# A change to a kernel

A Trainium2 kernel in raw Bass. Each change is traced through the code before it is run; then its result is given, and at the end why.

## The inputs

From the reference program:

~~~python
D_MODEL = 1024
BATCH = 1
SEQ = 1024
DEPTH = 1
CTX_LEN = 256
GRID_W = 64
EPS = 1e-6
N_MOD = 6
A_WIDTH = D_MODEL
A_GROUPS = 8
A_GROUP_DIM = A_WIDTH // A_GROUPS
A_CHUNK = 128
B_HEADS = 4
B_DK = D_MODEL // 2 // B_HEADS
B_DV = D_MODEL // B_HEADS
B_QK_WIDTH = B_HEADS * B_DK
B_V_WIDTH = B_HEADS * B_DV
GATE_RANK = 16
GATE_TEMP = 16.0
GLA_CHUNK = 64
D_FF = ((8 * D_MODEL // 3 + 255) // 256) * 256
IN_SIZES = (A_WIDTH, A_WIDTH, B_QK_WIDTH, B_QK_WIDTH, B_V_WIDTH, B_V_WIDTH,
            GATE_RANK, GATE_RANK, D_MODEL, D_MODEL)
_first_inputs = first_inputs
_narrow_inputs = first_inputs
LRU_WIDTH = D_MODEL
LRU_HEADS = 16
LRU_BLOCK = LRU_WIDTH // LRU_HEADS
CONV_WIDTH = 4
CONV_LEFT = 2
RGLRU_C = 8.0
N_DIR = 2
N_HEADS = 16
N_KV_HEADS = 4
HEAD_DIM = 64
GROUP = N_HEADS // N_KV_HEADS
WINDOW = 128
BLOCK = 128
D_FF_2 = ((8 * D_MODEL // 3 + 255) // 256) * 256
N_BRANCH = 2
Q_W = N_HEADS * HEAD_DIM
KV_W = N_KV_HEADS * HEAD_DIM
NEG_INF = -1e30
def setup_inputs(seed=0):
    out = dict(first_inputs(seed))
    for name, value in second_inputs(seed + 1).items():
        if name != "x":
            out[name + "_2"] = value
    return out
def setup_inputs(seed=0):
    import zlib
    import numpy as np
    out = dict(_drawn_inputs(seed))
    spreads = {}
    factors = {'b_alpha_f': 7.525,
     'b_alpha_b': 5.873,
     'b_gate_2': 33.739,
     'lru_ba_2': 61.502,
     'lru_bx_2': 42.102,
     'attn_sink_2': 8.0}
    for name, (base, spread) in spreads.items():
        noise = np.random.default_rng([zlib.crc32(name.encode()), seed]).standard_normal(out[name].shape)
        drawn = base * np.exp(spread * noise) if base else spread * noise
        out[name] = __import__('jax').numpy.asarray(drawn.astype(out[name].dtype))
    for name, factor in factors.items():
        out[name] = (out[name] * factor).astype(out[name].dtype)
    return out
~~~

## The kernel

This version passes the check below. Parts that the changes do not touch are left out, as marked.

~~~python
from contextlib import ExitStack
import numpy as np
import concourse.bass as bass
from concourse import mybir
F = mybir.dt.float32
R = mybir.dt.float32r
I32 = mybir.dt.int32
# ... lines 8 to 13 stand in the diff
EPS = 1e-6
NW = 4
NS = 2
NT = 4
# ... lines 18 to 23 stand in the diff
                continue
            if isinstance(t, list):
                self.wait(*t)
            elif self.seen.get(t[0], 0) < t[1]:
                self.seen[t[0]] = t[1]
                self.eng.wait_ge(self.sems(t[0]), t[1])
# ... lines 30 to 39 stand in the diff
        self.eng, self.n = eng, n
    def __call__(self, key, out, in_, *tokens):
        self.eng.wait(*tokens)
        self.n[key] = self.n.get(key, 0) + 16
        self.eng.eng.dma_start(out, in_).then_inc(self.eng.sems(key), 16)
        return (key, self.n[key])
def weight_order():
    order = [("al", 0)]
# ... lines 48 to 63 left out
    order = []
# ... lines 65 to 70 left out
def program(nc, D, out):
    top = ExitStack()
    with top:
# ... lines 74 to 78 left out
        PE, AC, DV, PO, SP = (Engine(n, e, sems) for n, e in (("pe", nc.tensor), ("ac", nc.scalar), ("dv", nc.vector), ("po", nc.gpsimd), ("sp", nc.sync)))
        dma = Dma(SP, {})
        dma_out = Dma(PO, dma.n)
        cnt = [0]
        def alloc(stack, shape, dt, name="t"):
            cnt[0] += 1
            return stack.enter_context(nc.sbuf_tensor(f"s_{name}{cnt[0]}", shape, dt))
        def A(shape, dt, name="t"):
            return alloc(top, shape, dt, name)
        def scratch(name, shape):
            return nc.dram_tensor("d_" + name, shape, F, kind="Internal").ap()
        XH = A([128, 8, T], R, "xh")
        XL = A([128, 8, T], R, "xl")
        WH = A([128, NW, 1024], R, "wh")
        WL = A([128, NW, 1024], R, "wl")
        WS = A([128, NS, 1024], F, "ws")
        RES = A([128, 8, T], F, "res")
        TMP = A([128, NT, 512], F, "tmp")
        ACC = A([128, T], F, "acc")
        RB = A([128, T], F, "rb")
        ident = A([128, 128], F, "ident")
        ones = A([128, 128], F, "ones")
        MOD = A([128, 48], F, "mod")
        MODC = A([128, 16], F, "modc")
        VEC = A([128, 240], F, "vec")
# ... lines 104 to 109 stand in the diff
        t_id = dma("ident", ident[:], D["ident"])
        t_ones = DV.do(lambda e: e.memset(ones[:], 1.0))
        t_eps = DV.do(lambda e: e.memset(eps[:], EPS))
        V = {}
        at = 0
        for name, n in VECTORS:
            V[name] = at
            at += n
# ... lines 118 to 128 stand in the diff
        def wload_to(n):
            while state["loaded"] < min(n, len(order)):
                i = state["loaded"]
                name, m = order[i]
                src = D["W" + name][m]
                cols = src.shape[1]
# ... lines 135 to 141 stand in the diff
                cols = D["W" + order[i][0]][order[i][1]].shape[1]
                hi, lo, src = WH[:, w, 0:cols], WL[:, w, 0:cols], WS[:, s, 0:cols]
                t1 = AC.do(lambda e: e.activation(hi, src, ACT.Copy), wload[i], wfree.get(i - NW))
                t2 = DV.do(lambda e: e.tensor_tensor(lo, src, hi.bitcast(F), ALU.subtract), wload[i], t1)
                wsplit[i] = [t1, t2]
                state["split"] += 1
        def wget(name, m):
            i = state["next"]
# ... lines 150 to 173 stand in the diff
                    w = i % NW
                    o = B[b][0:M, 0:n]
                    wh, wl = WH[:, w, k * M:(k + 1) * M], WL[:, w, k * M:(k + 1) * M]
                    if k == 0:
                        PE.wait(bfree[b], wsplit[i])
                    PE.quiet(lambda e: e.matmul(o, wh, xh, start=(k == 0), stop=False))
                    PE.quiet(lambda e: e.matmul(o, wh, xl, start=False, stop=False))
                    f = (lambda e: e.matmul(o, wl, xh, start=False, stop=(k == 7)))
                    if k < 7:
                        PE.quiet(f)
                    else:
                        out.append((b, PE.do(f)))
            return out
        def product(i, half, **kw):
            return products([i], half, **kw)[0]
        def split_to(hi, lo, src, *tokens):
            t1 = AC.do(lambda e: e.activation(hi, src, ACT.Copy), *tokens)
            t2 = DV.do(lambda e: e.tensor_tensor(lo, src, hi.bitcast(F), ALU.subtract), t1, *tokens)
            return [t1, t2]
        later = []
        def run_later():
            todo, later[:] = later[:], []
            for f in todo:
# ... lines 197 to 203 stand in the diff
        def store(s, dst, src, name, *tokens):
            t = dma_out(f"so{s}", dst, src, *tokens)
            ring["free"][s] = t
# ... lines 207 to 240 stand in the diff
                    t2 = AC.do(lambda e: e.activation(h, q, ACT.Copy), t1, free)
                if todo:
                    todo()
                def todo(s=s, q=q, h=h, l=l, k=k, t2=t2):
                    if shift:
                        t3 = DV.do(lambda e: e.scalar_tensor_tensor(out=l, in0=q, scalar=shift(k), in1=h.bitcast(F), op0=ALU.add, op1=ALU.subtract), t2, free)
                    else:
                        t3 = DV.do(lambda e: e.tensor_tensor(l, q, h.bitcast(F), ALU.subtract), t2, free)
# ... lines 249 to 254 stand in the diff
        pc = ExitStack()
        CH = alloc(pc, [128, 8, TC], R, "ch")
        CL = alloc(pc, [128, 8, TC], R, "cl")
        p0 = ExitStack()
# ... lines 259 to 265 stand in the diff
        tad = [None, None]
        tx = [None] * 8
        tacc = [None, None]
        txc = dma("xc", XC[:], D["ctxT"])
        for k in range(8):
            t = dma(f"ad{k % 2}", AD[:, k % 2, :], D["ada"][k], tad[k % 2])
            tx[k] = dma(f"x{k}", RES[:, k, :], D["xT"][k])
# ... lines 273 to 278 left out
        tc_ = None
        for k in range(8):
            s, fr = take()
            q, x = TMP[:, s, 0:TC], XC[:, k, :]
            if k == 0:
                tc_ = AC.do(lambda e: e.activation(RB[:, 0:TC], x, ACT.Square), txc)
            else:
                t1 = AC.do(lambda e: e.activation(q, x, ACT.Square), txc, fr)
                tc_ = DV.do(lambda e: e.tensor_tensor(RB[:, 0:TC], RB[:, 0:TC], q, ALU.add), t1, tc_)
# ... lines 288 to 302 left out
        bada = VEC[:, V["b_ada"]:V["b_ada"] + 16]
        t_m1 = DV.do(lambda e: e.tensor_tensor(MOD[:, 0:16], mp[:, 0, :], bada, ALU.add), t, t_vec)
        t_m2 = DV.do(lambda e: e.tensor_tensor(MODC[:, 0:16], mp[:, 1, :], bada, ALU.add))
        bfree[0] = t_m2
# ... lines 307 to 325 stand in the diff
        dV = scratch("v", [10, 128, 1024])
        dVm = scratch("vm", [8, 128, 1024])
        dU = scratch("u", [8, 128, T])
# ... lines 329 to 334 left out
        banks["use"] = [0, 1, 2]
        def parts(ctx):
            p = [(TC, 0, 512, (XH, XL), None), (TC + 512, 1, 512, (XH, XL), None)]
# ... lines 338 to 343 stand in the diff
        LG = alloc(p1, [128, 2, 2, 512], F, "lg")
        cmask = alloc(p1, [128, 512], F, "cmask")
        cb = alloc(p1, [128, 1024], F, "cb")
        aw = alloc(p1, [128, 1024], F, "aw")
        t_wal = dma("wal", WA0[:], D["walpha"])
        t_cm = dma("cmask", cmask[:], D["cmask"])
        t_cb = dma("cb", cb[:], D["crow"])
        t_cb = AC.do(lambda e: e.activation(cb[:, :], cb[:, :], ACT.Silu), t_cb)
        t1 = AC.do(lambda e: e.activation(WAL[:, :, :], WA0[:, :, :], ACT.Copy), t_wal)
# ... lines 353 to 369 left out
        def project(name, m, ctx, put):
            i = wget(name, m)
            for col, h, n, X, tok in parts(ctx):
                b, t = product(i, h, X=X, n=n, tok=tok)
                run_later()
                put(m, col, n, B[b][:, 0:n], b, t)
                yield
            wdone(i, t)
        def put_plain(dst, name, off, scale=1.0):
            def put(m, col, n, ps, b, t):
                s, fr = take()
                o = TMP[:, s, 0:n]
                t2 = AC.do(lambda e: e.activation(o, ps, ACT.Copy, scale=scale), t, fr)
                bfree[b] = t2
                store(s, dst[m][:, col - off:col - off + n], o, (name, m), t2)
            return put
        def put_turned(dst, name, off, tbank):
            def put(m, col, n, ps, b, t):
                q = vf["i"] % 4
                vf["i"] += 1
                o = VF[q][:, 0:n]
                t2 = AC.do(lambda e: e.activation(o, ps, ACT.Copy), t, vf["free"][q])
                bfree[b] = t2
                def go():
                    vf["free"][q] = turned(o, n, col - off, m, dst, name, t2, tbank)
                later.append(go)
            return put
        def run(g):
            for _ in g:
                pass
        def beside(fill, work, rate, due=0.0):
            for _ in fill:
                due += rate
                while due >= 1:
                    due -= 1
                    next(work, 0)
                yield
# ... lines 407 to 429 stand in the diff
            for d in range(2):
                for h in range(4):
                    for col, n, ta in tal:
# ... lines 433 to 437 left out
                        bias = vec("b_al", 4 * d + h)
                        g0, g1 = LG[:, q, 0, 0:n], LG[:, q, 1, 0:n]
                        ps = B[b][:, 0:n]
# ... lines 441 to 443 left out
                        t3 = AC.do(lambda e: e.activation(g0, g0, ACT.Exp, scale=-1.0), t1)
# ... lines 445 to 465 left out
        def side():
            a, b = decays(), mods()
            for _ in range(60):
                next(a, 0)
                next(b, 0)
                yield
        run(beside(projections(), side(), 1))
        run_later()
# ... lines 474 to 479 stand in the diff
        TB, AB, KB, VB = 2, 3, 4, 5
        OB = [6, 7]
        gb, gk, gq = S2([128, 4, 128], F, "gb"), S2([128, 4, 128], F, "gk"), S2([128, 4, 128], F, "gq")
        gv = S2([128, 1024], F, "gv")
        ee_, ki_, ks_, kT_ = (S2([128, 4, 128], F, "e"), S2([128, 4, 128], F, "ki"), S2([128, 4, 128], F, "ks"), S2([128, 4, 128], F, "kt"))
        att = S2([128, 4, 128], F, "att")
# ... lines 486 to 494 left out
        def gla(d, pair, ctx):
            col = pair * 128
            fr = g_free[d]
            b, k, q, v, ee, ki, ks, kT, EB, EP = (x[d] for x in (gb, gk, gq, gv, ee_, ki_, ks_, kT_, EB_, EP_))
            tb = dma(f"gb{d}", b[:], dB[d][:, :, col:col + 128].rearrange("h p t -> p h t"), written[f"b{d}"], fr.get("b"))
# ... lines 500 to 611 left out
        def fill(names):
            table = {"v": (dVm, "vm"), "u": (dU, "u"), "r": (dR, "r"), "ga": (dGA, "ga"), "gb": (dGB, "gb")}
            for n in names:
                dst, key = table[n]
                put = put_turned(dst, key, TC, TB) if n == "v" else put_plain(dst, key, TC)
                for m in range(8):
                    yield from project(n, m, False, put)
        run(beside(fill(["v", "u", "r"]), in_turn(direction(0), direction(1), 2), 102 / 48))
# ... lines 620 to 625 stand in the diff
        lg = S3([128, 2, 1024], F, "lng")
        bs = S3([128, 1024], F, "bs")
        wsp = S3([128, 1024], F, "wsp")
# ... lines 629 to 635 left out
        def mlp():
# ... lines 637 to 706 left out
            for half in range(2):
                for m in range(8):
                    q = j % 3
                    j += 1
                    tu = dma(f"ld{q}", ld[:, q, :], dR[m][:, half * 512:half * 512 + 512], written[("r", m)], ldf[q])
# ... lines 712 to 719 left out
                    tg = AC.do(lambda e: e.activation(ld[:, q, :], ld[:, q, :], ACT.Silu), tu)
                    s, fr = take()
                    o = TMP[:, s, :]
                    t1 = DV.do(lambda e: e.scalar_tensor_tensor(out=o, in0=B[bk][:, :], scalar=vec("gn", m), in1=ld[:, q, :], op0=ALU.mult, op1=ALU.mult), t, tg, fr)
                    bfree[bk] = t1
                    ldf[q] = t1
                    store(s, dBo[m][:, half * 512:half * 512 + 512], o, ("bo", m), t1)
                    yield
            mt["oT"] = t
        run(beside(fill(["ga", "gb"]), mlp(), 56 / 30))
# ... lines 730 to 735 stand in the diff
        FH = alloc(p4, [128, 4, T], R, "fh")
        FL = alloc(p4, [128, 4, T], R, "fl")
        lqs = {"i": 0, "free": [None] * NQ}
        def fetch(src, name, *tokens):
# ... lines 740 to 753 left out
        def pairs(name, after, then=None):
            for p in range(4):
                ws = [wget(name, 2 * p), wget(name, 2 * p + 1)]
# ... lines 757 to 767 left out
        def gated(gate, key, add, toks):
            def after(m, h, b, t):
                q, tl = fetch(gate[m][:, h * 512:h * 512 + 512], key)
                y = RES[:, m, h * 512:h * 512 + 512]
                g = lq[:, q, :]
                ts = AC.do(lambda e: e.activation(g, g, ACT.Sigmoid), tl)
                if not add:
                    t1 = DV.do(lambda e: e.tensor_tensor(y, B[b][:, :], g, ALU.mult), t, ts, mt["oT"])
                    bfree[b] = t1
                else:
                    t0 = DV.do(lambda e: e.tensor_tensor(g, B[b][:, :], g, ALU.mult), t, ts)
                    bfree[b] = t0
                    t1 = DV.do(lambda e: e.tensor_tensor(y, y, g, ALU.add), t0)
                lqs["free"][q] = t1
                toks[(m, h)] = t1
# ... lines 783 to 794 left out
        def residual(gain, xsrc, key, tr, tacc):
            def after(m, h, b, t):
                q, tl = fetch(xsrc[m][:, h * 512:h * 512 + 512], key)
                y = RES[:, m, h * 512:h * 512 + 512]
                t1 = DV.do(lambda e: e.scalar_tensor_tensor(out=y, in0=B[b][:, :], scalar=gain(m), in1=lq[:, q, :], op0=ALU.mult, op1=ALU.add), t, tl, ygone.get((m, h)))
# ... lines 800 to 847 stand in the diff
                ws = [wget(two, t) for t in g]
                for h in range(2):
                    for m in range(8):
                        b = bank()
                        o = B[b][:, :]
                        for x, (i, tt) in enumerate(zip(ws, g)):
# ... lines 854 to 859 left out
                            if x < 1:
                                PE.quiet(f)
                            else:
                                t = PE.do(f)
                        y = RES[:, m, h * 512:h * 512 + 512]
# ... lines 865 to 927 stand in the diff
        dZ1 = scratch("z1", [8, 128, T])
        dM = scratch("mg", [8, 128, T])
        dQ2 = scratch("q2", [8, 128, T])
# ... lines 931 to 936 stand in the diff
        Rg = [RES[:, 2, :], RES[:, 3, :]]
        Ig = [RES[:, 4, :], RES[:, 5, :]]
        UP = S5([128, T + 3], F, "up")
        UH = S5([128, T], R, "uh")
        UL = S5([128, T], R, "ul")
        GL = S5([128, T], F, "gl")
        Z0 = S5([128, T], F, "z0")
        BD = S5([128, 512], F, "bd")
# ... lines 945 to 951 left out
        t1 = AC.do(lambda e: e.activation(s1, lam, ACT.Abs))
        t1 = AC.do(lambda e: e.activation(s1, s1, ACT.Exp, scale=-1.0), t1)
        t1 = AC.do(lambda e: e.activation(s1, s1, ACT.Ln, bias=ones[:, 0:1]), t1)
        t2 = DV.do(lambda e: e.tensor_scalar(s2, lam, -1.0, 0.0, ALU.mult, ALU.max))
        t2 = DV.do(lambda e: e.tensor_tensor(s2, s2, s1, ALU.add), t1, t2)
        t_spl = DV.do(lambda e: e.tensor_scalar(SPL[:, :], s2, -8.0, None, ALU.mult), t2)
# ... lines 958 to 964 stand in the diff
        def conv(m):
            UC = UCs[m % 2]
            tu = dma("up", UP[:, 2:T + 2], dU2[m], written[("u2", m)], fr.get("UP"), t_up)
            tb = dma("bd", BD[:], D["lruw"][m], fr.get("BD"))
# ... lines 969 to 981 left out
        def lru_tile(m):
            UC = UCs[m % 2]
            tuc, tbs, tsp = cv[m]
            tg = dma("gl", GL[:], dG2[m], written[("g2", m)], fr.get("GL"))
# ... lines 986 to 1051 left out
        def lru():
            yield from conv(0)
            yield
            for m in range(8):
# ... lines 1056 to 1062 left out
                while live:
                    live = next(front, 0) is None
                    live2 = next(back, 0) is None
# ... lines 1066 to 1084 stand in the diff
                yield from project("g2", m, False, pg)
                yield from project("z0", m, False, pz0)
            for m in range(2):
                yield from project("k2", m, False, put_plain(dK2, "k2", TC))
            for m in range(2):
                yield from project("v2", m, False, put_turned(dV2, "v2", TC, 2))
            for m in range(4):
                yield from project("q2", m, False, put_plain(dQ2, "q2", TC, scale=0.125))
            for m in range(4):
                yield from project("z1", m, False, put_tanh)
        vf["free"] = [xtok[0][7] + xtok[1][7]] * 4
        run(beside(fill_b(), lru(), 80 / 64))
# ... lines 1097 to 1102 stand in the diff
        K2 = S6([128, 2, T], R, "k2")
        QS = [S6([128, 4, 128], R, "qs") for _ in range(3)]
        PT = [S6([128, 4, 3, 128], F, "pt") for _ in range(2)]
        PR = [RES[:, 0:2, :].rearrange("p a t -> p (a t)")[:, 0:1536].rearrange("p (h s) -> p h s", h=4), S6([128, 4, 384], F, "pr"), S6([128, 4, 384], F, "pr")]
        Vt = RES[:, 3:6, :].rearrange("p a t -> p (a t)").rearrange("p (c q f) -> p c q f", c=8, q=2)
        QD = [ACC[:, 0:512].rearrange("p (h t) -> p h t", h=4), ACC[:, 512:1024].rearrange("p (h t) -> p h t", h=4),
              RB[:, 0:512].rearrange("p (h t) -> p h t", h=4)]
        KD = [RES[:, 7, :], RES[:, 2, :]]
# ... lines 1111 to 1118 left out
        one = {}
        units = [(pair, blk, kv) for pair in range(2) for blk in range(8) for kv in range(2)]
        def key_load(pair, x):
            src = dK2[pair][64 * x:64 * x + 64, :]
# ... lines 1123 to 1276 left out
        for q in range(2):
            for x in range(2):
                tV.append(dma(f"vt{q}{x}", Vt[:, :, q, 128 * x:128 * x + 64], dV2[:, :, 128 * q + 64 * x:128 * q + 64 * x + 64].rearrange("c p f -> p c f"), written["v2"], t_v0))
        one["sb"] = 0
        run(beside(fill_c(), attention(), 1, -1))
# ... lines 1282 to 1287 stand in the diff
        FL = alloc(p4, [128, 4, T], R, "fl")
        lqs["free"] = [None] * NQ
        banks["use"] = list(range(8))
        for h in range(2):
            load_split(dY, "y", h, pe_now())
# ... lines 1293 to 1307 stand in the diff
        p4.close()
VECTORS = [("b_ada", 48), ("n1", 8), ("n2", 8), ("b_al", 8), ("gn", 8), ("nm2", 8), ("lam", 16), ("lba", 16), ("lbx", 16),
           ("cw", 32), ("cb", 8), ("bg", 16), ("sink", 16), ("nf2", 8), ("nfin", 8), ("fin1", 8)]
assert sum(n for _, n in VECTORS) <= 240
def layout(x, c, ctx, c_ctx, w_ada, b_ada, norm1_g, w_in, ln_v_g, ln_v_b, w_spatial, b_spatial,
# ... lines 1313 to 1324 left out
    D = {}
# ... lines 1326 to 1363 left out
    bg = b_gate_2[0].reshape(2, 1024)[:, perm]
# ... lines 1365 to 1396 left out
~~~

## The check

Each version is built for the chip and then run in the instruction-level simulator with its race detector on. The run must end, and the outputs must be finite and agree with the reference within bounds. A version can fail by a data race, a semaphore race, a deadlock, NaN or inf, wrong values, a read of memory that it has not written, or a refusal by the build. The simulator fills memory that was never written with NaN and refuses most reads of bytes that still belong to an earlier tile. The race detector takes semaphore waits and drains, with what follows from them, as order. Queue order serves between TensorE's matmuls and transposes, except in the row-tile case below; on another engine it does not order a compute instruction's write after an earlier compute instruction's read, whatever the distance. It also counts as data races, when nothing orders them, two engines on one PSUM bank and 32-partition quadrant, reads included; two matmuls from different row tiles of one tiling mode into one bank and quadrant; and two Pool instructions in which different Q7 cores both read or both write the same 16 partitions, the cores being counted from each operand's start partition. A wait on an engine's compute instruction covers its earlier compute instructions. Most reads of SBUF or PSUM bytes last written under another tensor's name are refused, padding included.

## Change 1, to the kernel above

~~~diff
--- before.py
+++ after.py
@@ -8,6 +8,7 @@
 ALU = mybir.AluOpType
 ACT = mybir.ActivationFunctionType
 AX = mybir.AxisListType
+MARKS = []
 T = 1024
 TC = 256
 NF = 22
@@ -18,6 +19,7 @@
 class Engine:
     def __init__(self, name, eng, sems):
         self.name, self.eng, self.sems, self.n, self.seen = name, eng, sems, 0, {}
+        self.cnt = 0
     def wait(self, *tokens):
         for t in tokens:
             if t is None:
@@ -30,10 +32,12 @@
     def do(self, fn, *tokens):
         self.wait(*tokens)
         self.n += 1
+        self.cnt += 1
         fn(self.eng).then_inc(self.sems(self.name), 1)
         return (self.name, self.n)
     def quiet(self, fn, *tokens):
         self.wait(*tokens)
+        self.cnt += 1
         fn(self.eng)
 class Dma:
     def __init__(self, eng, n):
@@ -104,6 +108,9 @@
         GS = A([128, 24], F, "gs")
         eps = A([128, 1], F, "eps")
         BG2 = A([128, 8], F, "bg2")
+        RC = A([128, 3, 4], F, "rc")
+        R12 = A([128, 2, 4], F, "r12")
+        FN = A([128, 8], F, "fn")
         B = [top.enter_context(nc.psum_tensor(f"p_{i}", [128, 512], F)) for i in range(8)]
         bfree = [None] * 8
         t_vec = dma("vec", VEC[:], D["vec"])
@@ -118,11 +125,16 @@
         t_bg2 = DV.do(lambda e: e.tensor_scalar(BG2[:, :], VEC[:, V["bg"] + 8:V["bg"] + 16], 0.5, None, ALU.mult), t_vec)
         def vec(name, m):
             return VEC[:, V[name] + m:V[name] + m + 1]
+        def mark(name):
+            MARKS.append((name, PE.cnt))
+        def so_far(skip=()):
+            t = [(e.name, e.n) for e in (PE, AC, DV, PO) if e.n]
+            return t + [(k, v) for k, v in dma.n.items() if not k.startswith(("ws",) + tuple(skip))]
+        def join(tokens):
+            for e in (AC, DV, PO, SP):
+                e.wait(tokens)
         def barrier(skip=()):
-            t = [(e.name, e.n) for e in (PE, AC, DV) if e.n]
-            t += [(k, v) for k, v in dma.n.items() if not k.startswith(("ws",) + tuple(skip))]
-            for e in (AC, DV, SP):
-                e.wait(t)
+            join(so_far(skip))
         order = weight_order()
         wsplit, wfree, wload = {}, {}, {}
         state = {"next": 0, "loaded": 0, "split": 0}
@@ -135,7 +147,7 @@
                 wload[i] = dma(f"ws{i % NS}", WS[:, i % NS, 0:cols], src, wsplit.get(i - NS))
                 state["loaded"] += 1
         def wsplit_to(n):
-            while state["split"] < min(n, len(order)):
+            while state["split"] < min(n, len(order)) and (state["split"] < NW or state["split"] - NW in wfree):
                 i = state["split"]
                 wload_to(i + 1)
                 s, w = i % NS, i % NW
@@ -150,24 +162,30 @@
             assert order[i] == (name, m), (order[i], name, m)
             state["next"] += 1
             wsplit_to(i + 3)
-            wload_to(i + 5)
+            wload_to(state["split"] + NS)
+            assert i in wsplit
             return i
         def wdone(i, token):
             wfree[i] = token
+            wsplit_to(state["next"] + 2)
         banks = {"use": [0, 1, 2], "n": 0}
         def bank():
             b = banks["use"][banks["n"] % len(banks["use"])]
             banks["n"] += 1
             return b
         xtok = [[None] * 8, [None] * 8]
-        def products(ws, half, M=128, X=None, n=512, tok=None, mid=None):
+        defer = {}
+        def products(ws, half, M=128, X=None, n=512, tok=None, mids=None):
             H, L = X or (XH, XL)
             tok = tok or xtok[half]
             bs = [bank() for _ in ws]
+            mids = dict(mids or {}, **{})
+            mids.update(defer)
+            defer.clear()
             out = []
             for k in range(8):
-                if k == 5 and mid:
-                    mid()
+                if k in mids:
+                    mids[k]()
                 PE.wait(tok[k])
                 xh, xl = H[:, k, half * n:half * n + n], L[:, k, half * n:half * n + n]
                 for b, i in zip(bs, ws):
@@ -197,7 +215,10 @@
                 f()
         written = {}
         ring = {"i": 0, "free": [None] * NT}
+        pinned = set()
         def take():
+            while ring["i"] % NT in pinned:
+                ring["i"] += 1
             s = ring["i"] % NT
             ring["i"] += 1
             return s, ring["free"][s]
@@ -207,34 +228,70 @@
             for key in {name, name[0] if isinstance(name, tuple) else name}:
                 written.setdefault(key, []).append(t)
             return t
-        def square_sum(x, c, n, first, tx, tacc):
-            a = ACC[:, c:c + n]
+        def square_sum(x, c, n, first, tx, tacc, eng=None, acc=None, scale=1.0):
+            a = (acc if acc is not None else ACC)[:, c:c + n]
             if first:
-                return AC.do(lambda e: e.activation(a, x, ACT.Square), tx, tacc)
+                return AC.do(lambda e: e.activation(a, x, ACT.Square, scale=scale), tx, tacc)
             s, fr = take()
             q = TMP[:, s, 0:n]
-            t1 = AC.do(lambda e: e.activation(q, x, ACT.Square), tx, fr)
-            t2 = DV.do(lambda e: e.tensor_tensor(a, a, q, ALU.add), t1, tacc)
+            t1 = AC.do(lambda e: e.activation(q, x, ACT.Square, scale=scale), tx, fr)
+            t2 = (eng or DV).do(lambda e: e.tensor_tensor(a, a, q, ALU.add), t1, tacc)
             ring["free"][s] = t2
             return t2
-        def rms_sum(c, n, tacc):
+        rc = {"i": 0, "free": [None] * 3}
+        def rms_cols(c, n, tacc, acc=None):
+            a = acc if acc is not None else ACC
             b = bank()
-            t = PE.do(lambda e: e.matmul(B[b][:, 0:n], ones[:], ACC[:, c:c + n], start=True, stop=True), bfree[b], tacc, t_ones)
+            for j in range(n // 128):
+                f = (lambda e: e.matmul(B[b][:, j:j + 1], a[:, c + 128 * j:c + 128 * j + 128], ones[:, 0:1], start=True, stop=True))
+                if j < n // 128 - 1:
+                    PE.quiet(f, bfree[b], tacc, t_ones)
+                else:
+                    t = PE.do(f, bfree[b], tacc, t_ones)
             return b, t
-        def rms_scale(c, n, bt, trb):
+        def root(r, ps, t, *more):
+            t1 = AC.do(lambda e: e.activation(r, ps, ACT.Sqrt, bias=eps[:, 0:1], scale=1.0 / 1024), t, t_eps, *more)
+            return t1, DV.do(lambda e: e.reciprocal(r, r), t1)
+        def diagonal(r, n, t):
+            s, fr = take()
+            pinned.add(s)
+            m = n // 128
+            o = TMP[:, s, 0:n].rearrange("p (c t) -> p c t", c=m)
+            return s, DV.do(lambda e: e.tensor_tensor(o, ident[:, :].rearrange("p (o t) -> p o t", o=1).to_broadcast([128, m, 128]),
+                                                      r.rearrange("p (c o) -> p c o", o=1).to_broadcast([128, m, 128]), ALU.mult), t, t_id, fr)
+        def spread(st, n):
+            s, t = st
+            b = bank()
+            t2 = PE.do(lambda e: e.matmul(B[b][:, 0:n], ones[:], TMP[:, s, 0:n], start=True, stop=True), t, bfree[b])
+            ring["free"][s] = t2
+            pinned.discard(s)
+            return b, t2
+        def rms_root(bt, n):
             b, t = bt
-            r = RB[:, c:c + n]
-            t2 = AC.do(lambda e: e.activation(r, B[b][:, 0:n], ACT.Sqrt, bias=eps[:, 0:1], scale=1.0 / 1024), t, t_eps, trb)
-            bfree[b] = t2
-            return DV.do(lambda e: e.reciprocal(r, r), t2)
-        def norm_tiles(src, c, n, trb, scale, shift, H, L, ready, free):
+            q = rc["i"] % 3
+            rc["i"] += 1
+            r = RC[:, q, 0:n // 128]
+            t1, t2 = root(r, B[b][:, 0:n // 128], t, rc["free"][q])
+            bfree[b] = t1
+            return q, r, t2
+        def rms_diagonal(qrt, n):
+            q, r, t = qrt
+            st = diagonal(r, n, t)
+            rc["free"][q] = st[1]
+            return st
+        def rms_scale(bt, n):
+            return rms_diagonal(rms_root(bt, n), n)
+        def norm_tiles(src, c, n, bt, scale, shift, H, L, ready, free, tg=None, hooks=None):
             outs, todo = [], None
-            r = RB[:, c:c + n]
+            b, trb = bt
+            r = B[b][:, 0:n]
             for k in range(8):
+                if hooks and k in hooks:
+                    hooks[k]()
                 s, fr = take()
                 q, x = TMP[:, s, 0:n], src[:, k, c:c + n]
                 h, l = H[:, k, c:c + n], L[:, k, c:c + n]
-                t1 = DV.do(lambda e: e.scalar_tensor_tensor(out=q, in0=x, scalar=scale(k), in1=r, op0=ALU.mult, op1=ALU.mult), trb, ready[k], fr)
+                t1 = DV.do(lambda e: e.scalar_tensor_tensor(out=q, in0=x, scalar=scale(k), in1=r, op0=ALU.mult, op1=ALU.mult), trb, tg, ready[k], fr)
                 if shift:
                     t2 = AC.do(lambda e: e.activation(h, q, ACT.Identity, bias=shift(k)), t1, free)
                 else:
@@ -249,6 +306,7 @@
                     ring["free"][s] = [t2, t3]
                     outs.append([t2, t3])
             todo()
+            bfree[b] = t1
             return outs
         def pe_now():
             return ("pe", PE.n)
@@ -259,7 +317,7 @@
         sc2 = alloc(p0, [128, 8, 2], F, "sc2")
         AD = alloc(p0, [128, 2, 2048], F, "ad")
         XC = alloc(p0, [128, 8, TC], F, "xc")
-        mrow = WS[0:2, :, :].rearrange("p s n -> p (s n)")
+        mrow = alloc(p0, [2, 2048], F, "mrow")
         t_cc = dma("cc", sc2[:], D["cc"])
         t_sc = AC.do(lambda e: e.activation(sc2[:, :, :], sc2[:, :, :], ACT.Silu), t_cc)
         banks["use"] = [4, 5, 6, 7]
@@ -307,19 +365,16 @@
         n1 = VEC[:, V["n1"]:V["n1"] + 8]
         t_g1 = DV.do(lambda e: e.scalar_tensor_tensor(out=GS[:, 0:8], in0=MOD[:, 8:16], scalar=1.0, in1=n1, op0=ALU.add, op1=ALU.mult), t_m1)
         t_g2 = DV.do(lambda e: e.scalar_tensor_tensor(out=GS[:, 8:16], in0=MODC[:, 8:16], scalar=1.0, in1=n1, op0=ALU.add, op1=ALU.mult), t_m2)
-        b = bank()
-        t = PE.do(lambda e: e.matmul(B[b][:, 0:TC], ones[:], RB[:, 0:TC], start=True, stop=True), tc_, t_ones)
-        trc = rms_scale(0, TC, (b, t), t)
-        bt = [rms_sum(512 * h, 512, tacc[h]) for h in range(2)]
-        ctok = norm_tiles(XC, 0, TC, [trc, t_g2], lambda k: GS[:, 8 + k:9 + k], lambda k: MODC[:, k:k + 1], CH, CL, [txc] * 8, None)
+        wsplit_to(NW)
+        st = [rms_root(rms_cols(0, TC, tc_, RB), TC)]
         for h in range(2):
-            trb = rms_scale(512 * h, 512, bt[h], ctok[7] if h == 0 else None)
-            xtok[h] = norm_tiles(RES, 512 * h, 512, [trb, t_g1], lambda k: GS[:, k:k + 1], lambda k: MOD[:, k:k + 1], XH, XL, tx, None)
-        wload[-1] = t_m2
-        barrier(("vec", "ident"))
-        wsplit_to(2)
-        wload_to(3)
-        p0.close()
+            st.append(rms_root(rms_cols(512 * h, 512, tacc[h]), 512))
+        ctok = norm_tiles(XC, 0, TC, spread(rms_diagonal(st[0], TC), TC), lambda k: GS[:, 8 + k:9 + k], lambda k: MODC[:, k:k + 1], CH, CL, [txc] * 8, None, t_g2)
+        norm1 = lambda h: norm_tiles(RES, 512 * h, 512, spread(rms_diagonal(st[1 + h], 512), 512), lambda k: GS[:, k:k + 1], lambda k: MOD[:, k:k + 1], XH, XL, tx, None, t_g1)
+        xtok[0] = norm1(0)
+        free0 = so_far(("vec", "ident"))
+        xtok[1] = norm1(1)
+        mark("proj")
         dB = [scratch("bf", [4, 128, T + TC]), scratch("bb", [4, 128, T + TC])]
         dK = scratch("k", [4, 128, T + TC])
         dQ = scratch("q", [4, 128, T])
@@ -338,6 +393,8 @@
             if ctx:
                 p = [(0, 0, 256, (CH, CL), ctok)] + p
             return p
+        p0.close()
+        join(free0)
         AL = alloc(p1, [128, T + TC], R, "al")
         WAL = alloc(p1, [128, 2, 512], R, "wal")
         WA0 = alloc(p1, [128, 2, 512], F, "wa0")
@@ -407,23 +464,29 @@
             for _ in work:
                 yield
         def projections():
-            for m in range(4):
-                yield from project("k", m, True, put_plain(dK, "k", 0))
+            yield from project("k", 3, True, putk)
             for m in range(8):
                 yield from project("vv", m, True, put_turned(dV, "v", 0, 3))
             for m in range(4):
                 yield from project("q", m, False, put_plain(dQ, "q", TC, scale=float(128 ** -0.5)))
-        i = wget("al", 0)
+        banks["use"] = list(range(8))
+        ws = [wget("al", 0)] + [wget("k", m) for m in range(3)]
         tal = []
+        putk = put_plain(dK, "k", 0)
         for col, h, n, X, tok in parts(True):
-            b, t = product(i, h, X=X, n=n, tok=tok)
+            r = products(ws, h, X=X, n=n, tok=tok)
+            b, t = r[0]
             o = AL[:, col:col + n]
             t2 = AC.do(lambda e: e.activation(o, B[b][:, 0:n], ACT.Copy), t)
             lo = AL[32:64, col:col + n]
             t3 = DV.do(lambda e: e.tensor_tensor(lo, B[b][32:64, 0:n], lo.bitcast(F), ALU.subtract), t2)
             bfree[b] = t3
             tal.append((col, n, [t2, t3]))
-        wdone(i, t)
+            for m in range(3):
+                putk(m, col, n, B[r[1 + m][0]][:, 0:n], *r[1 + m])
+        for i in ws:
+            wdone(i, r[-1][1])
+        banks["use"] = [0, 1, 2]
         def decays():
             tlg = [None, None]
             j = 0
@@ -474,6 +537,7 @@
         barrier(("st", "so"))
         p1.close()
         pc.close()
+        mark("gla")
         p2 = ExitStack()
         S2 = lambda shape, dt, name="t": [alloc(p2, shape, dt, name) for _ in range(2)]
         banks["use"] = [0, 1]
@@ -620,6 +684,7 @@
         run_later()
         barrier(("st", "so"))
         p2.close()
+        mark("mlp")
         p3 = ExitStack()
         S3 = lambda shape, dt, name="t": alloc(p3, shape, dt, name)
         vn = S3([128, 4, 1024], F, "vn")
@@ -730,6 +795,7 @@
         run_later()
         barrier(("st", "so"))
         p3.close()
+        mark("branches")
         p4 = ExitStack()
         NQ = 4
         lq = alloc(p4, [128, NQ, 512], F, "lq")
@@ -800,48 +866,38 @@
                 bfree[b] = t1
                 lqs["free"][q] = t1
                 tr[(m, h)] = t1
-                tacc[h] = square_sum(y, 512 * h, 512, m == 0, t1, tacc[h])
+                tacc[h] = square_sum(y, 512 * h, 512, m == 0, t1, tacc[h], eng=PO)
             return after
-        def normed(scale, shift, tr, tacc):
-            def then(h, t):
-                bt = rms_sum(512 * h, 512, tacc[h]) if h else None
-                if h == 0:
-                    pend["mid"] = lambda: pend.update(bt=rms_sum(0, 512, tacc[0]), done=None)
-                    pend["fin"] = lambda: finish(0, pend["bt"], t)
-                else:
-                    finish(1, bt, t)
-            def finish(h, bt, t):
-                trb = rms_scale(512 * h, 512, bt, None)
-                xtok[h] = norm_tiles(RES, 512 * h, 512, trb, scale, shift, XH, XL, [tr[(k, h)] for k in range(8)], t)
-            return then
-        pend = {}
         def pairs_normed(name, after, scale, shift, tr, tacc):
+            st = {}
+            def norm(h, free, hooks=None):
+                xtok[h] = norm_tiles(RES, 512 * h, 512, spread(st[h], 512), scale, shift, XH, XL, [tr[(k, h)] for k in range(8)], free, hooks=hooks)
+            def sums(h):
+                st[h] = rms_scale(rms_cols(512 * h, 512, tacc[h]), 512)
             for p in range(4):
                 ws = [wget(name, 2 * p), wget(name, 2 * p + 1)]
                 for h in range(2):
-                    mid = None
-                    if p == 3 and h == 1:
-                        mid = lambda: pend.update(bt=rms_sum(0, 512, tacc[0]))
-                    r = products(ws, h, mid=mid)
-                    if mid:
-                        first_half(scale, shift, tr, t0)
-                    for x, (b, t) in enumerate(r):
-                        after(2 * p + x, h, b, t)
+                    last = p == 3 and h == 1
+                    r = products(ws, h, mids={4: lambda: sums(0)} if last else None)
+                    def rest():
+                        for x, (b, t) in enumerate(r):
+                            after(2 * p + x, h, b, t)
+                    if last:
+                        norm(0, t0, {3: rest})
+                    else:
+                        rest()
                     if h == 0:
-                        t0 = t
+                        t0 = r[1][1]
                 for i in ws:
-                    wdone(i, t)
-            second_half(scale, shift, tr, tacc, t)
-        def first_half(scale, shift, tr, t):
-            trb = rms_scale(0, 512, pend["bt"], None)
-            xtok[0] = norm_tiles(RES, 0, 512, trb, scale, shift, XH, XL, [tr[(k, 0)] for k in range(8)], t)
-        def second_half(scale, shift, tr, tacc, t):
-            trb = rms_scale(512, 512, rms_sum(512, 512, tacc[1]), None)
-            xtok[1] = norm_tiles(RES, 512, 512, trb, scale, shift, XH, XL, [tr[(k, 1)] for k in range(8)], t)
+                    wdone(i, r[1][1])
+            t1 = r[1][1]
+            defer[3] = lambda: sums(1)
+            defer[6] = lambda: norm(1, t1)
+        mark("wo")
         tr, tacc = {}, [None, None]
         pairs_normed("wo", residual(lambda m: MOD[:, 16 + m:17 + m], D["xT"], None, tr, tacc),
                      lambda k: GS[:, 16 + k:17 + k], lambda k: MOD[:, 24 + k:25 + k], tr, tacc)
-        def ffn(one, two, gate_first, gain, tr, tacc, mid_last):
+        def ffn(one, two, gate_first, gain, tr, tacc, mid_last, sums):
             ffree = [None] * 4
             ftok = {}
             def second(g, last):
@@ -865,63 +921,85 @@
                         tr[(m, h)] = DV.do(lambda e: e.scalar_tensor_tensor(out=y, in0=B[b][:, :], scalar=gain(m), in1=y, op0=ALU.mult, op1=ALU.add), t, tr.get((m, h)))
                         bfree[b] = tr[(m, h)]
                         if last:
-                            tacc[h] = square_sum(y, 512 * h, 512, m == 0, tr[(m, h)], tacc[h])
-                            if h == 1 and m == 2:
-                                mid_last()
+                            sums(m, h, y)
+                            if h == 1 and m in mid_last:
+                                mid_last[m]()
                 for i in ws:
                     wdone(i, t)
                 for tt in g:
                     ffree[tt % 4] = t
+            def first(tt, ws, h):
+                s = tt % 4
+                r = products(ws, h)
+                (bg, tg), (bu, tu) = r if gate_first else r[::-1]
+                q, fr = take()
+                y = TMP[:, q, :]
+                t2 = AC.do(lambda e: e.activation(y, B[bg][:, :], ACT.Silu), tg, fr)
+                t3 = DV.do(lambda e: e.tensor_tensor(y, B[bu][:, :], y, ALU.mult), tu, t2)
+                bfree[bg], bfree[bu] = t2, t3
+                ftok[(tt, h)] = split_to(FH[:, s, h * 512:h * 512 + 512], FL[:, s, h * 512:h * 512 + 512], y, t3, ffree[s])
+                ring["free"][q] = ftok[(tt, h)]
+                ffn_x[h] = r[1][1]
             for gi, g in enumerate(GROUPS):
-                for tt in g:
-                    ws = [wget(one, tt), wget(one, NF + tt)]
-                    s = tt % 4
+                if gi == 0:
+                    ws = {tt: [wget(one, tt), wget(one, NF + tt)] for tt in g}
                     for h in range(2):
-                        r = products(ws, h)
-                        (bg, tg), (bu, tu) = r if gate_first else r[::-1]
-                        q, fr = take()
-                        y = TMP[:, q, :]
-                        t2 = AC.do(lambda e: e.activation(y, B[bg][:, :], ACT.Silu), tg, fr)
-                        t3 = DV.do(lambda e: e.tensor_tensor(y, B[bu][:, :], y, ALU.mult), tu, t2)
-                        bfree[bg], bfree[bu] = t2, t3
-                        ftok[(tt, h)] = split_to(FH[:, s, h * 512:h * 512 + 512], FL[:, s, h * 512:h * 512 + 512], y, t3, ffree[s])
-                        ring["free"][q] = ftok[(tt, h)]
-                    for i in ws:
-                        wdone(i, r[1][1])
-                    ffn_x["last"] = r[1][1]
+                        for tt in g:
+                            first(tt, ws[tt], h)
+                    for tt in g:
+                        for i in ws[tt]:
+                            wdone(i, ffn_x[1])
+                else:
+                    for tt in g:
+                        ws = [wget(one, tt), wget(one, NF + tt)]
+                        for h in range(2):
+                            first(tt, ws, h)
+                        for i in ws:
+                            wdone(i, ffn_x[1])
                 if gi:
                     second(GROUPS[gi - 1], False)
             second(GROUPS[-1], True)
         ffn_x = {}
+        mark("ffn1")
         dX = scratch("x2", [8, 128, T])
         xst = {}
         tacc = [None, None]
         tfin = {}
-        def between(h):
+        t_fn = DV.do(lambda e: e.tensor_tensor(FN[:, :], VEC[:, V["fin1"]:V["fin1"] + 8], VEC[:, V["nm2"]:V["nm2"] + 8], ALU.mult), t_vec)
+        tacc2 = [None, None]
+        two = {}
+        def sums1(m, h, y):
+            tacc2[h] = square_sum(y, 512 * h, 512, m == 0, tr[(m, h)], tacc2[h], acc=RB, scale=vec("fin1", m))
+            tacc[h] = square_sum(y, 512 * h, 512, m == 0, tr[(m, h)], tacc[h], eng=PO)
+        def cols2(h):
+            b1, t1 = rms_cols(512 * h, 512, tacc[h])
+            b2, t2 = rms_cols(512 * h, 512, tacc2[h], RB)
+            r, r12 = RC[:, h, :], R12[:, h, :]
+            ta, tb = root(r, B[b1][:, 0:4], t1, rc["free"])
+            bfree[b1] = ta
+            t = DV.do(lambda e: e.tensor_tensor(r12, B[b2][:, 0:4], r, ALU.mult), t2, tb)
+            bfree[b2] = t
+            t = DV.do(lambda e: e.tensor_tensor(r12, r12, r, ALU.mult), t)
+            ta, t = root(r12, r12, t)
+            t = DV.do(lambda e: e.tensor_tensor(r12, r12, r, ALU.mult), t)
+            two[h] = [diagonal(r12, 512, t), diagonal(r, 512, tb)]
+            rc["free"][h] = two[h][1][1]
+        def norm2(h, free, hooks=None):
             c = 512 * h
-            trb = rms_scale(c, 512, rms_sum(c, 512, tacc[h]), None)
-            ta = None
+            b12 = spread(two[h][0], 512)
+            b, t1 = spread(two[h][1], 512)
+            xtok[h] = norm_tiles(RES, c, 512, b12, lambda k: FN[:, k:k + 1], None, XH, XL, [tr[(k, h)] for k in range(8)], free, t_fn, hooks)
             for k in range(8):
                 x = RES[:, k, c:c + 512]
-                t = DV.do(lambda e: e.scalar_tensor_tensor(out=x, in0=x, scalar=vec("fin1", k), in1=RB[:, c:c + 512], op0=ALU.mult, op1=ALU.mult), trb)
-                tfin[(k, h)] = t
-                ta = square_sum(x, c, 512, k == 0, t, ta or trb)
-                xst[(k, h)] = dma(f"x{k}", dX[k][:, c:c + 512], x, t)
+                t = DV.do(lambda e: e.scalar_tensor_tensor(out=x, in0=x, scalar=vec("fin1", k), in1=B[b][:, :], op0=ALU.mult, op1=ALU.mult), t1)
+                xst[(k, h)] = dma_out(f"xo{k}", dX[k][:, c:c + 512], x, t)
                 written.setdefault("x2", []).append(xst[(k, h)])
-            return ta
-        def again(h, ta, free):
-            c = 512 * h
-            trb = rms_scale(c, 512, rms_sum(c, 512, ta), None)
-            xtok[h] = norm_tiles(RES, c, 512, trb, lambda k: vec("nm2", k), None, XH, XL, [tfin[(k, h)] for k in range(8)], free)
-        def mid1():
-            ta = between(0)
-            pend["again"] = lambda: again(0, ta, ffn_x["last"])
-        ffn("f1", "f2", False, lambda m: MOD[:, 40 + m:41 + m], tr, tacc, mid1)
-        pend["again"]()
-        again(1, between(1), ffn_x["last"])
-        wsplit_to(state["next"] + 2)
-        barrier(("x",))
-        p4.close()
+            bfree[b] = t
+        ffn("f1", "f2", False, lambda m: MOD[:, 40 + m:41 + m], tr, tacc, {2: lambda: cols2(0), 4: lambda: norm2(0, ffn_x[0])}, sums1)
+        free_ffn = so_far(("xo",))
+        defer[3] = lambda: cols2(1)
+        defer[6] = lambda: norm2(1, ffn_x[1])
+        mark("lru")
         dU2 = scratch("u2", [8, 128, T])
         dG2 = scratch("g2", [8, 128, T])
         dZ0 = scratch("z0", [8, 128, T])
@@ -931,6 +1009,16 @@
         dK2 = scratch("k2", [2, 128, T])
         dV2 = scratch("v2", [8, 128, 256])
         dY = scratch("y", [8, 128, T])
+        pu, pg, pz0 = put_plain(dU2, "u2", TC), put_plain(dG2, "g2", TC), put_plain(dZ0, "z0", TC)
+        ws = [wget(n, 0) for n in ("u2", "g2", "z0")]
+        for h in range(2):
+            r = products(ws, h)
+            for put, (b, t) in zip((pu, pg, pz0), r):
+                put(0, TC + 512 * h, 512, B[b][:, :], b, t)
+        for i in ws:
+            wdone(i, r[2][1])
+        p4.close()
+        join(free_ffn)
         p5 = ExitStack()
         S5 = lambda shape, dt, name="t": alloc(p5, shape, dt, name)
         UCs, HH, SQ = [RES[:, 0, :], RES[:, 1, :]], RES[:, 6, :], RES[:, 7, :]
@@ -958,7 +1046,7 @@
         t_up = DV.do(lambda e: e.memset(UP[:], 0.0))
         banks["use"] = [0, 1]
         fr = {}
-        xs = list(xst.values())
+        xs = list(xst.values()) + xtok[0] + xtok[1]
         for k in (("UC", 0), ("UC", 1), "HH", "SQ", ("G", 0), ("G", 1)):
             fr[k] = xs
         mid = {"n": 0}
@@ -1066,19 +1154,6 @@
                     live = live or live2
                     if live:
                         yield
-        def fill_pair(a, b, ka, kb, pa, pb):
-            ws = [wget(ka, a), wget(kb, b)]
-            for h in range(2):
-                r = products(ws, h)
-                pa(a, TC + 512 * h, 512, B[r[0][0]][:, :], *r[0])
-                pb(b, TC + 512 * h, 512, B[r[1][0]][:, :], *r[1])
-            for i in ws:
-                wdone(i, r[1][1])
-        pu, pg, pz0 = put_plain(dU2, "u2", TC), put_plain(dG2, "g2", TC), put_plain(dZ0, "z0", TC)
-        banks["use"] = [0, 1, 2, 3]
-        fill_pair(0, 0, "u2", "g2", pu, pg)
-        run(project("z0", 0, False, pz0))
-        banks["use"] = [0, 1]
         def fill_b():
             for m in range(1, 8):
                 yield from project("u2", m, False, pu)
@@ -1097,6 +1172,7 @@
         run_later()
         barrier(("st", "so"))
         p5.close()
+        mark("att")
         p6 = ExitStack()
         S6 = lambda shape, dt, name="t": alloc(p6, shape, dt, name)
         K1 = S6([128, 2, T], R, "k1")
@@ -1282,6 +1358,7 @@
         run_later()
         barrier()
         p6.close()
+        mark("wo2")
         p4 = ExitStack()
         lq = alloc(p4, [128, NQ, 512], F, "lq")
         FH = alloc(p4, [128, 4, T], R, "fh")
@@ -1293,15 +1370,24 @@
         ygone.clear()
         tr, tacc = {}, [None, None]
         pairs_normed("wo2", residual(lambda m: ones[:, 0:1], dX, "x2", tr, tacc), lambda k: vec("nf2", k), None, tr, tacc)
+        mark("ffn2")
         tacc = [None, None]
+        def sums2(m, h, y):
+            tacc[h] = square_sum(y, 512 * h, 512, m == 0, tr[(m, h)], tacc[h], eng=PO if h == 0 else DV)
+        fin = {}
+        def last_sums(h):
+            fin[h] = rms_scale(rms_cols(512 * h, 512, tacc[h]), 512)
         def last_norm(h):
             c = 512 * h
-            trb = rms_scale(c, 512, rms_sum(c, 512, tacc[h]), None)
+            b, trb = spread(fin[h], 512)
             for k in range(8):
                 x = RES[:, k, c:c + 512]
-                t = DV.do(lambda e: e.scalar_tensor_tensor(out=x, in0=x, scalar=vec("nfin", k), in1=RB[:, c:c + 512], op0=ALU.mult, op1=ALU.mult), trb)
+                t = DV.do(lambda e: e.scalar_tensor_tensor(out=x, in0=x, scalar=vec("nfin", k), in1=B[b][:, :], op0=ALU.mult, op1=ALU.mult), trb)
                 dma(f"x{k}", out[k][:, c:c + 512], x, t)
-        ffn("f12", "f22", True, lambda m: ones[:, 0:1], tr, tacc, lambda: last_norm(0))
+            bfree[b] = t
+        ffn("f12", "f22", True, lambda m: ones[:, 0:1], tr, tacc, {2: lambda: last_sums(0), 4: lambda: last_norm(0)}, sums2)
+        mark("fin")
+        last_sums(1)
         last_norm(1)
         assert state["next"] == len(order)
         SP.wait([(k, v) for k, v in dma.n.items()])
~~~

### Trace

1. Hunks in order.
- `MARKS`, `cnt`, `mark`: counters only.
- New SBUF tiles RC, R12, FN. `barrier` becomes `so_far` plus `join`, with PO added.
- `wsplit_to` gains a `wfree` condition and `wdone` splits ahead.
- `products` takes `mids` and `defer`. `take` skips `pinned`.
- `square_sum` gains an engine, a destination and a scale. The row-sum matmul becomes `rms_cols`, `root`, `diagonal`, `spread`, and `norm_tiles` reads 1/rms from PSUM.
- `mrow` gets its own tile. The first barrier becomes `free0` and `join(free0)`, after norm1(1). al and k 0..2 run together over 8 banks.
- `pairs_normed` defers half 1. `ffn` reorders group 0. The two norms between the blocks are fused. The lru start moves ahead of `p4.close()`, and x2 stores move to the PO queue as `xo{k}`.

2. Does p0 still fit? XH and XL 65536, WH and WL 32768, WS 8192, RES 32768, TMP 8192, ACC and RB 8192: 155648. The small tiles are ident 512, ones 512, MOD 192, MODC 64, VEC 960, GS 96, eps 4, BG2 32, RC 48, R12 32, FN 32: 2484. CH and CL add 16384; sc2 64, AD 16384, XC 8192, mrow 8192 add 32832. The total is 207348, against about 208 KiB usable by the Trainium skill's SBUF page. It fits. The other phases grow by 112 bytes.

3. Weight slots. al, k0, k1, k2 are i = 0..3. `wsplit_to(NW)` splits all four, so `assert i in wsplit` holds. After the loop, `wdone(0)` allows split 4 and so on. In ffn group 0, `if x < 1` in `second` shows pairs, so four weights are held. Take b as the last wo weight: split b+4 needs b in `wfree`, which `wdone(i, r[1][1])` has stored. `wload_to(split + NS)` needs wsplit up to split-1, which exists. The lru start holds three. No assert trips on the printed lines.

4. p0 bytes reused by p1. XC is last read in the ctx `norm_tiles`; AD, sc2 and mrow are read earlier. norm1(1), outside it, touches RES, TMP, XH, XL and a bank, and reads RC, ident, ones, GS and MOD, none of them in p0. AC, DV, PO and SP wait in `join(free0)` before AL or WA0 is written. ACC and RB are read by the three `rms_cols`, also before `free0`. Whether lines 353-369 or 445-465 touch RES is not printed.

5. `rms_cols` arithmetic. `matmul(B[b][:, j:j+1], a[:, 128 columns], ones[:, 0:1])` puts token 128j+p's sum on partition p. Each start clears the bank's bits, not its data, as the skill's PSUM page states, and nothing accumulates, so earlier columns stay. `diagonal` gives ident[p,t]*r[p,c]. `spread` with ones yields r of token 128c+t on every partition. For n=256 there are two columns. Values agree with the old form.

6. Fused norm. S1 is the sum of x², S2 the sum of (fin1·x)². r12 first holds S2·r², then `root` gives 1/sqrt(r²S2/1024+eps), and the last multiply adds r. FN = fin1·nm2. That equals the second norm of x·r·fin1. Each step waits for the one before; `root(r12, r12, t)` is ordered by t.

7. PSUM operands. `norm_tiles` has in0 in SBUF and in1 in PSUM; cols2 has B[b2] and r. One PSUM input each. The PO adds use only ACC and TMP, both SBUF, and start at partition 0, so each Q7 core keeps its own partitions.

8. TMP slots: can a hook take a slot whose `todo` is pending? In `norm(0, t0, {3: rest})`, let k=0,1,2 take 0,1,2; slot 2 is pending. `rest` takes 3 and 0, k=3 takes 1, then todo(2) runs. Slot 2 is untouched. With two diagonals pinned in cols2(0), two slots remain for the m=3,4 sums, each given a free token at once. `spread` unpins both before `norm_tiles`.

9. Banks in the deferred calls. At lru, products takes 3, cols2 takes 2, norm2 takes 2: seven distinct of eight. The next call takes the eighth and two whose `bfree` is then set by the puts. In wo the last call takes 2, sums 1 and the spread 1. In the al phase parts take 4, 4, 4, and the third reuses banks with `bfree` set by t3 or by put_plain. Banks 1..3, used before without a printed `bfree`, are covered by `PE.wait(tok[k])` on ctok, whose AC and DV tokens follow those reads.

10. In-place RES write in norm2: DV reads RES[k] in `norm_tiles` and later writes it with only the PE token t1. Queue order does not serve here. The final `todo()` makes DV wait for AC's t2 at k=7, and AC had waited for DV's t1 at k=7. Every DV read, and every earlier AC Square on that half, is therefore complete. The write is ordered.

11. RES and ACC reuse by lru. `fr[k] = xs` holds all `xst`, plus xtok[0] and xtok[1]. norm2(1) ran at k=6 of the first lru product, so xtok[1] is the new list. The xo DMA waits t, the DV write. `vf["free"]` also uses xtok, later than cols2(1)'s PE reads. FH, FL and lq are last used before `free_ffn`, and nothing afterwards touches p4. s1 and s2 are declared in lines left out.

12. Semaphores. `xo{k}` goes to 16 and then 32, and xs waits for both; the old x{k} had the same shape on SP. In `join(free_ffn)` an older `so{s}` value is waited on after newer stores, but the writer of slot s had waited for the older one through the `take` chain. Those stores cannot mix.

13. ACC rewrite in ffn: AC's Square at m=0 waits tr[(0,h)], which waited for a PE product after `rms_cols`. RC slots: cols2 waits on the whole `rc["free"]`. Every wait names an instruction already emitted, so no cycle arises. The caller in lines 757-767 is not printed; whether it names the removed `pend` cannot be seen.

14. Weighing. No printed line yields a fault. The riskiest new access is the in-place DV write of RES after `norm_tiles`, closed by the t2 wait in the last `todo()`. Next are the lru tiles over p4's bytes, closed by `join(free_ffn)`. Residual risk lies in hidden lines that leaned on the full barriers and in the paired xo increments. The forecast is a pass.

Verdict before the run: it passes the check (chance of passing: 77 in 100).

### Result

The version passed the check.

## Why change 1 passed

A near version failed with a data race:

~~~text
RaceCondition: Single-core race (core 0)
WRITE(s_tmp7) without proper synchronization with prior op READ(s_tmp7) which is PE instruction #60, but this WRITE is only synchronized with PE instructions through #59.
Prior Instruction I-374 :  PE Matmult wait:S[q_ac]>=34 out=[dt.float32@p_4_set:[[512, 128], [1, 512]]] in=[dt.float32@s_tmp7_set+1536:[[2048, 128], [1, 512]], dt.float32@s_ones11_set:[[128, 128], [1, 128]]] start_tensor_calc=True stop_tensor_calc=True tile_size=(128, 128) tile_position=(0, 0)  update:S[q_pe]++1
[cut]
~~~

From that version to this one (the hunks that bear on the fault; 3 others are left out):

~~~diff
--- before.py
+++ after.py
@@ -216,5 +216,8 @@
         written = {}
         ring = {"i": 0, "free": [None] * NT}
+        pinned = set()
         def take():
+            while ring["i"] % NT in pinned:
+                ring["i"] += 1
             s = ring["i"] % NT
             ring["i"] += 1
@@ -252,4 +255,5 @@
         def diagonal(r, n, t):
             s, fr = take()
+            pinned.add(s)
             m = n // 128
             o = TMP[:, s, 0:n].rearrange("p (c t) -> p c t", c=m)
@@ -261,15 +265,21 @@
             t2 = PE.do(lambda e: e.matmul(B[b][:, 0:n], ones[:], TMP[:, s, 0:n], start=True, stop=True), t, bfree[b])
             ring["free"][s] = t2
+            pinned.discard(s)
             return b, t2
-        def rms_scale(bt, n):
+        def rms_root(bt, n):
             b, t = bt
-            q = rc["i"] % 2
+            q = rc["i"] % 3
             rc["i"] += 1
             r = RC[:, q, 0:n // 128]
             t1, t2 = root(r, B[b][:, 0:n // 128], t, rc["free"][q])
             bfree[b] = t1
-            st = diagonal(r, n, t2)
+            return q, r, t2
+        def rms_diagonal(qrt, n):
+            q, r, t = qrt
+            st = diagonal(r, n, t)
             rc["free"][q] = st[1]
             return st
+        def rms_scale(bt, n):
+            return rms_diagonal(rms_root(bt, n), n)
         def norm_tiles(src, c, n, bt, scale, shift, H, L, ready, free, tg=None, hooks=None):
             outs, todo = [], None
@@ -357,9 +367,9 @@
         t_g2 = DV.do(lambda e: e.scalar_tensor_tensor(out=GS[:, 8:16], in0=MODC[:, 8:16], scalar=1.0, in1=n1, op0=ALU.add, op1=ALU.mult), t_m2)
         wsplit_to(NW)
-        st = [rms_scale(rms_cols(0, TC, tc_, RB), TC)]
+        st = [rms_root(rms_cols(0, TC, tc_, RB), TC)]
         for h in range(2):
-            st.append(rms_scale(rms_cols(512 * h, 512, tacc[h]), 512))
-        ctok = norm_tiles(XC, 0, TC, spread(st[0], TC), lambda k: GS[:, 8 + k:9 + k], lambda k: MODC[:, k:k + 1], CH, CL, [txc] * 8, None, t_g2)
-        norm1 = lambda h: norm_tiles(RES, 512 * h, 512, spread(st[1 + h], 512), lambda k: GS[:, k:k + 1], lambda k: MOD[:, k:k + 1], XH, XL, tx, None, t_g1)
+            st.append(rms_root(rms_cols(512 * h, 512, tacc[h]), 512))
+        ctok = norm_tiles(XC, 0, TC, spread(rms_diagonal(st[0], TC), TC), lambda k: GS[:, 8 + k:9 + k], lambda k: MODC[:, k:k + 1], CH, CL, [txc] * 8, None, t_g2)
+        norm1 = lambda h: norm_tiles(RES, 512 * h, 512, spread(rms_diagonal(st[1 + h], 512), 512), lambda k: GS[:, k:k + 1], lambda k: MOD[:, k:k + 1], XH, XL, tx, None, t_g1)
         xtok[0] = norm1(0)
         free0 = so_far(("vec", "ident"))
~~~

The place most easily broken is a TMP slot that holds a diagonal between `diagonal` and its `spread`. The slot's free token is renewed only in `spread`, by `ring["free"][s] = t2`. Until then a `take()` that comes round hands the slot out with its old token, and the new writer does not wait for the PE read.

The near version did this at the start. Its three `rms_scale` calls filled three of the four slots. `spread(st[0], TC)` released one, and the eight takes of the ctx `norm_tiles` then handed out each of the two slots still held twice. The message shows a PE matmul with `s_ones11` and `s_tmp7_set+1536`, 512 columns: slot 3, read by a 512-wide `spread`. The write is ordered only through PE #59, while the read is #60. The writer is not named; likely it is a `norm_tiles` write.

In this version, at the start, `rms_root` leaves only small columns in RC, and each `rms_diagonal` there is made just before its `spread`. `pinned.add(s)` with `while ring["i"] % NT in pinned` skips a held slot until `pinned.discard(s)`. The pin is also needed between `cols2(0)` and `norm2(0)`: two slots are held while m = 3 and m = 4 take two each.

The deciding rule, that a write on another engine needs synchronization that covers the earlier read, comes from the message; the slot accounting comes from the code.

The trace in hindsight. The forecast was right. Step 8 decided it: it traced the pending slots by hand and found "two slots remain for the m=3,4 sums", which the code confirms. The totals recount: 155648, 2484, 32832 and 207348 bytes over the printed tiles. The trace never walked the three root sums at the start, where the near version raced, and it named the in-place RES write as riskiest. Step 12 leaned partly on the old `x{k}` having the same shape, and steps 2, 4, 9, 11 and 13 touch left-out tiles or lines. The pass settles the paired `xo{k}` increments, the unprinted uses of banks 1..3 and the hidden code around the barriers for the simulator; on the chip they are not run.

To carry over. When a ring slot is filled now and read by a later call, count every `take()` between the fill and the read, and check that the slot is skipped or its free token already names that read.
